# A change to a kernel

A Trainium2 kernel in raw Bass. Each change is traced through the code before it is run; then its result is given, and at the end why.

## The inputs

From the reference program:

~~~python
D_MODEL = 1024
BATCH = 1
SEQ = 512
DEPTH = 1
CHUNK = 64
HEAD_DIM = 64
CONV_GROUPS = 8
CONV_DIM = CONV_GROUPS * HEAD_DIM
RWKV_HEADS = 8
RWKV_DIM = RWKV_HEADS * HEAD_DIM
MIX_DIM = CONV_DIM + RWKV_DIM
CONV_K = 3
DECAY_RANK = 64
ICLR_RANK = 64
GATE_RANK = 160
D_FF = 2816
RWKV_COLS = 3 * RWKV_DIM + DECAY_RANK + ICLR_RANK + GATE_RANK
IN_COLS = 3 * CONV_DIM + RWKV_COLS
RMS_EPS = 1e-6
GN_EPS = HEAD_DIM * 1e-5
DEPTH_2 = 2
Q_BLOCK = 128
EPS = 1e-6
GLA_HEADS = 4
GLA_DK = 64
GLA_DV = 128
GLA_RANK = 16
GLA_TAU = 16.0
DSA_HEADS = 4
DSA_HD = 128
IDX_HEADS = 8
IDX_HD = 64
TOPK_MAX = 256
DIFF_HEADS = 4
DIFF_HD = 64
BR_W = 512
N_BRANCH = 3
N_IN = int(sum(SIZES))
SPLIT_AT = [int(s) for s in np.cumsum(SIZES)[:-1]]
F32 = jnp.float32
_drawn_inputs = setup_inputs
def setup_inputs(seed=0):
    out = dict(first_inputs(seed))
    for name, value in second_inputs(seed + 1).items():
        if name != "x":
            out[name + "_2"] = value
    return out
def setup_inputs(seed=0):
    import zlib
    import numpy as np
    out = dict(_drawn_inputs(seed))
    spreads = {}
    factors = {'w2': 2.688,
     'a0': 2.822,
     'k_k': 5.236,
     'k_a': 4.63,
     'lnx_w': 5.042,
     'lnx_b': 7.663,
     'post_mix_g': 2.888,
     'pre_ffn_g': 2.881,
     'ffn_conv_b': 4.502,
     'post_ffn_g': 4.039,
     'norm_g_2': 3.809,
     'gla_ba_2': 3.949,
     'gla_norm_g_2': 8.0,
     'dsa_qn_g_2': 8.0,
     'dsa_kn_g_2': 8.0,
     'diff_qn_g_2': 8.0,
     'diff_kn_g_2': 8.0,
     'diff_lq1_2': 4.373,
     'diff_lk1_2': 8.0,
     'diff_lq2_2': 3.369,
     'diff_lk2_2': 8.0}
    for name, (base, spread) in spreads.items():
        noise = np.random.default_rng([zlib.crc32(name.encode()), seed]).standard_normal(out[name].shape)
        drawn = base * np.exp(spread * noise) if base else spread * noise
        out[name] = __import__('jax').numpy.asarray(drawn.astype(out[name].dtype))
    for name, factor in factors.items():
        out[name] = (out[name] * factor).astype(out[name].dtype)
    return out
~~~

## The kernel

This version passes the check below. Parts that the changes do not touch are left out, as marked.

~~~python
import concourse.bass as bass
from concourse import mybir
F32 = mybir.dt.float32
F32R = mybir.dt.float32r
ALU = mybir.AluOpType
ACT = mybir.ActivationFunctionType
AX_X = mybir.AxisListType.X
P = 128
T = 512
D = 1024
TT = T // P
KT = D // P
# ... lines 13 to 16 left out
BR = 512
JT = BR // P
GN_EPS = 64 * 1e-5
DECAY = 0.6065306597126334
RS = 32
# ... lines 22 to 28 stand in the diff
    at, out = 0, {}
    for name, n in sizes:
        out[name] = at
        at += n
    return out, at
# ... lines 34 to 39 left out
class Panel:
    def __init__(self, name, pieces, kt, tokens, k0):
# ... lines 42 to 45 left out
        self.tokens = tokens
        self.w = sum(c[2] for c in pieces)
SHARED = ("seam", "w raw", "w hi half", "w hi", "w lo half", "w lo part", "w lo", "w used")
class Steps:
    def __init__(self, known=None):
        self.known = known
        self.found = {}
        self.moved = {}
class Engine:
    def __init__(self, steps, name, eng, sems):
        self.steps, self.name, self.eng, self.sems = steps, name, eng, sems
        self.done = sems.get(name)
        self.n, self.covered, self.stage = 0, {}, None
    def key(self, step):
        return step if self.stage is None or step[0] in SHARED else (self.stage, step)
    def counted(self, step):
        self.n += 1
        step = self.key(step)
        assert step not in self.steps.found, step
        self.steps.found[step] = (self.name, self.n)
    def alias(self, step, same):
        self.steps.found[self.key(step)] = self.steps.found[self.key(same)]
    def moved(self, step, name, dmas):
        self.steps.moved[name] = self.steps.moved.get(name, 0) + 16 * dmas
        step = self.key(step)
        assert step not in self.steps.found, step
        self.steps.found[step] = (name, self.steps.moved[name])
    def at(self, step):
        known = self.steps.known
        return known.found[self.key(step)][1] if known else 0
    def before(self, stage, step):
        known = self.steps.known
        return known.found[step if stage is None else (stage, step)][1] if known else 0
    def point(self, step):
        known = self.steps.known
        return self.sems[known.found[self.key(step)][0] if known else "pe"], self.at(step)
    def so_far(self):
        return self.n if self.steps.known else 0
    def wait_ge(self, sem, value):
        if self.covered.get(sem.name, 0) < value:
            self.covered[sem.name] = value
            self.eng.wait_ge(sem, value)
def lay_out(nc, A):
# ... lines 89 to 92 left out
        at = [start]
# ... lines 94 to 102 left out
    take, at = area(BASE)
# ... lines 104 to 126 left out
    take, at = area(m.arena)
# ... lines 128 to 135 left out
    m.APR = take("a_r", [P, 2, JT, T])
# ... lines 137 to 139 left out
    m.Vt = take("v_tokens", [P, TT, BR])
# ... lines 141 to 143 left out
    m.yT = take("y_feats", [P, JT, T])
# ... lines 145 to 150 left out
    m.S = take("state", [P, 2, JT, CK])
    m.stmp = take("state_tmp", [P, JT, CK])
# ... lines 153 to 157 left out
    take, at = area(shared)
# ... lines 159 to 182 left out
    take, at = area(m.low_at)
# ... lines 184 to 188 left out
    take, at = area(shared)
    bt_at = at[0]
    m.BT = [take("b_tokens0", [P, JT, P])]
    m.KT = take("k_tokens", [P, JT, P])
# ... lines 193 to 198 left out
    m.BT.append(place("b_tokens1", [P, JT, P], F32, inv_at + 8 * JT * CK))
    m.rhs = place("chunk_rhs", [P, JT, CK], F32, step_at)
    take, at = area(m.low_at)
    rb_at = at[0]
    m.RB = [take("scores_r_b0", [P, 2 * JT, CK]), place("scores_r_b1", [P, 2 * JT, CK], F32, inv_at)]
    ak_at = at[0]
    m.AK = take("scores_a_k", [P, 2 * JT, CK])
    m.Ti.append(place("inverse_step1", [P, 2, 2, JT, CK // 2], F32, at[0]))
    m.RK = take("scores_r_k", [P, 2 * JT, CK])
# ... lines 208 to 212 left out
    m.sa = place("chunk_sa", [P, BR], F32, ab_at)
    assert at[0] <= m.low_at + 4 * (JT * T + BR + T)
    take, at = area(m.APR_at)
# ... lines 216 to 226 left out
    take, at = area(m.arena)
# ... lines 228 to 233 left out
    take, at = area(m.arena)
# ... lines 235 to 252 left out
    step(q.affine_select(out=m.ident[:, :], in_=m.ident[:, :], compare_op=ALU.not_equal, fill=1.0, base=0,
                         pattern=[[-1, P]], channel_multiplier=1), "ident")
# ... lines 255 to 271 left out
        step(q.affine_select(out=m.smask_w[:, i, :], in_=m.smask_w[:, i, :], compare_op=ALU.is_ge if i else ALU.is_gt,
                        fill=0.0, base=0, pattern=[[1, P]], channel_multiplier=-1), ("table 15", i))
# ... lines 274 to 280 left out
        step(q.affine_select(out=v, in_=v, compare_op=ALU.is_ge, fill=0.0, base=-b,
                               pattern=[[-2 * b, P // (2 * b)], [0, b]], channel_multiplier=1), ("table 17", b))
    for v, b in lower:
        step(q.affine_select(out=v, in_=v, compare_op=ALU.is_ge, fill=0.0, base=2 * b - 1,
                               pattern=[[2 * b, P // (2 * b)], [0, b]], channel_multiplier=-1), ("table 18", b))
# ... lines 286 to 293 left out
def split_hi(act, m, g, n):
# ... lines 295 to 298 left out
    act.eng.activation(m.wh[:, g % 2, 0:n], m.raw[:, g % 2, 0:n], ACT.Copy).then_inc(act.done, 1)
    act.counted(("w hi", g))
def split_hi_halves(act, m, g, n):
# ... lines 302 to 304 left out
    for half in range(2):
        c = slice(n // 2 * half, n // 2 * (half + 1))
        act.wait_ge(act.done, act.so_far())
        act.eng.activation(m.wh[:, g % 2, c], m.raw[:, g % 2, c], ACT.Copy).then_inc(act.done, 1)
        act.counted(("w hi", g) if half else ("w hi half", g))
def split_hi_half(act, m, g, n, half):
# ... lines 311 to 314 left out
    act.eng.activation(m.wh[:, g % 2, c], m.raw[:, g % 2, c], ACT.Copy).then_inc(act.done, 1)
# ... lines 316 to 324 left out
def split_lo_part(eng, m, g, n, part, parts):
    c = slice(n // parts * part, n // parts * (part + 1))
    eng.wait_ge(eng.done, eng.so_far())
    eng.wait_ge(eng.sems["act"], eng.at(("w hi half", g) if 2 * part < parts else ("w hi", g)))
# ... lines 329 to 337 left out
def spare_hi(act, first, g, i):
# ... lines 339 to 341 left out
    act.eng.activation(hi[:, :], raw[:, :], ACT.Copy).then_inc(act.done, 1)
# ... lines 343 to 352 left out
    def key(self, step, *t):
        return ("seam", self.name, step) + t
# ... lines 355 to 376 left out
def seam_hi(act, m, seam, t):
    for q in range(2):
        act.wait_ge(act.done, act.so_far())
        act.wait_ge(act.sems["pe"], act.at(seam.key("turn", t, q)))
        act.eng.activation(m.hH[:, 4 * q:4 * q + 4, P * t:P * t + P],
                           m.PS[:, seam.bank(t, q), :].rearrange("p (a b) -> p a b", a=4), ACT.Copy).then_inc(act.done, 1)
        act.counted(seam.key("hi", t, q))
def seam_lo(dve, m, seam, t):
    for q in range(2):
        h = slice(4 * q, 4 * q + 4), slice(P * t, P * t + P)
# ... lines 387 to 433 left out
def quarter_sums(pe, m, out, kind, x, begin, end):
    for j in range(4):
        q = slice(RS * j, RS * j + RS)
        last = pe.eng.matmul(out[q, :], m.ind[:, kind, q], x[:, j, :], start=begin, stop=end, skip_group_check=True)
    return last
def quarter_spread(pe, m, kind, outs):
    for r in (m.rnH, m.rnL):
        for step, j, out in outs:
            q = slice(RS * j, RS * j + RS)
# ... lines 443 to 459 left out
class Banks:
    def __init__(self, pe):
        self.pe, self.reader = pe, {}
    def use(self, bank, reader):
        if bank in self.reader:
            owner, value = self.reader[bank]
            self.pe.wait_ge(self.pe.sems[owner], value)
        known = self.pe.steps.known
        self.reader[bank] = known.found[self.pe.key(reader)] if known else ("pe", 0)
def turn(pe, m, banks, step, bank, reader, blocks, rows=P, at=0):
    banks.use(bank, reader)
    m.bank[pe.key(step)] = bank
    for i, b in enumerate(blocks):
        n = b.shape[1]
        last = pe.eng.transpose(m.PS[0:n, bank, rows * i:rows * i + rows], b, m.ident[at:at + rows, at:at + rows])
    last.then_inc(pe.done, 1)
    pe.counted(step)
def project(pe, m, w, x, out, kt=KT, ks=None, opens=True):
    for k in range(kt) if ks is None else ks:
        for i, (a, b) in enumerate(((w[0], x[0]), (w[0], x[1]), (w[1], x[0]))):
            last = pe.eng.matmul(out, a(k), b(k), start=(opens and k == 0 and i == 0), stop=(k == kt - 1 and i == 2),
                                 skip_group_check=ks is not None)
    return last
def mixer(m, A, done, sems, seam):
    pe_done, act_done, dve_done, pool_done = (done[n] for n in ("pe", "act", "dve", "pool"))
    PS = m.PS
# ... lines 486 to 506 left out
    for p0, mu, dst in ((2, "mu_k", m.BK[:, 1]), (4, "mu_r", m.APR[:, 1]), (6, "mu_v", m.vq[:, :])):
# ... lines 508 to 511 left out
    def tok(s):
        return slice(CK * s, CK * s + CK)
# ... lines 514 to 527 left out
    def sync(E):
# ... lines 529 to 532 left out
        for p in range(NP):
# ... lines 534 to 549 left out
                        w_loaded[g % 2], 16)
            E.moved(("w raw", g), f"w_loaded{g % 2}", 2)
            if p == NP - 1:
                E.wait_ge(pe_done, E.at(("score 23 mm", TT - 1)))
                E.wait_ge(pe_done, E.at(("score 1 mm", TT - 1)))
# ... lines 555 to 561 stand in the diff
                                     up[:, :, DFF * h + P * i:DFF * h + P * i + P]).then_inc(up_loaded[i], 16)
                    E.moved(("w raw", NP + i), f"up_loaded{i}", 2)
                E.wait_ge(dve_done, E.at(("mix", TT - 1)))
                for t in range(TT):
                    sp.dma_start(m.x[:, t, :], A["x"][0, P * t:P * t + P, :]).then_inc(x_loaded[t], 16)
# ... lines 567 to 573 left out
    def tensor(E, banks):
        pe = E.eng
        aux = [0]
        def aux_bank(reader):
            b = 4 + aux[0] % 4
            aux[0] += 1
            banks.use(b, reader)
            return b
        def turned(step, reader, blocks, rows=P):
            b = 4 + aux[0] % 4
            aux[0] += 1
            turn(E, m, banks, step, b, reader, blocks, rows)
        def one(step, reader, lhsT, rhs):
            b = aux_bank(reader)
# ... lines 588 to 590 left out
        def panel(p, only=None):
            E.wait_ge(*E.point(("w lo", p)))
            H, L = view(m.wh, p), view(m.wl, p)
            for i in range((panels[p][2] + P - 1) // P):
# ... lines 595 to 597 left out
                b, c = 2 * (p % 2) + i, slice(P * i, P * i + n)
                banks.use(b, ("evac", p, i))
# ... lines 600 to 616 left out
        for j in range(4):
            banks.use(4 + j, ("n1", "lo", j))
# ... lines 619 to 630 left out
        c0 = slice(0, P), slice(P, 2 * P)
        for i in range(2):
            banks.use(i, ("evac", 0, i))
        banks.use(2, ("evac", 1, 0))
        E.wait_ge(act_done, E.at(("w hi half", FIRST)))
        for k in range(KT):
# ... lines 637 to 639 left out
            for i in range(2):
                pe.matmul(PS[:, i, :], H0[:, k, c0[i]], m.hH[:, k, :], start=k == 0, stop=False, skip_group_check=True)
            E.wait_ge(dve_done, E.at(("n1", "lo", k)))
            for i in range(2):
                pe.matmul(PS[:, i, :], H0[:, k, c0[i]], m.hL[:, k, :], start=False, stop=False, skip_group_check=True)
# ... lines 645 to 648 left out
        for k in range(KT):
            for x in (m.hH, m.hL):
                pe.matmul(PS[0:32, 2, :], H1[:, k, :], x[:, k, :], start=k == 0 and x is m.hH, stop=False,
                          skip_group_check=True)
        E.wait_ge(dve_done, E.at(("w lo", FIRST)))
        for i in range(2):
            for k in range(KT):
                last = pe.matmul(PS[:, i, :], L0[:, k, c0[i]], m.hH[:, k, :], start=False, stop=k == KT - 1,
                                 skip_group_check=True)
# ... lines 658 to 661 left out
        for k in range(KT):
            last = pe.matmul(PS[0:32, 2, :], L1[:, k, :], m.hH[:, k, :], start=False, stop=k == KT - 1,
                             skip_group_check=True)
# ... lines 665 to 677 left out
        panel(3, only=1)
        panel(4, only=0)
# ... lines 680 to 683 left out
        panel(4, only=1)
        panel(5, only=0)
# ... lines 686 to 692 left out
        panel(5, only=1)
# ... lines 694 to 698 left out
        panel(CONV, only=0)
# ... lines 700 to 702 left out
        panel(CONV, only=1)
        def turn_v(c):
            E.wait_ge(dve_done, E.at(("q", NZ - 1)))
            turn(E, m, banks, ("turn v", c), (1, 1, 4, 5)[c], ("v tokens", c), [m.vq[:, j, P * c:P * c + P] for j in range(JT)])
        def y_mean(t, b):
            E.wait_ge(dve_done, E.at(("y", 2 * t + 1)))
            banks.use(b, ("y centred", t))
            m.bank[E.key(("y mean", t))] = b
            pe.matmul(PS[:, b, :], m.bd[:, :], m.yT[:, :, P * t:P * t + P], start=True, stop=True).then_inc(pe_done, 1)
            E.counted(("y mean", t))
        def y_sums(t, b):
            E.wait_ge(act_done, E.at(("y sq", t)))
            banks.use(b, ("y var", t))
# ... lines 716 to 718 left out
        def y_spread(t, b):
            E.wait_ge(dve_done, E.at(("y rstd", t)))
            E.wait_ge(act_done, E.at(("spread rows", JT - 1)))
            banks.use(b, ("y scaled", t))
# ... lines 723 to 729 left out
        def fill(slot):
            steps = fill_steps[slot]
            what, t = Y_AT.get(slot, (None, 0))
            if what == "spread":
                y_spread(t, 1 - bank(*steps[0][0:2]))
            for p, i, k in steps:
                if k == 0:
                    E.wait_ge(*E.point(("w lo", p)))
                    banks.use(bank(p, i), ("evac", p, i))
                c = slice(P * i, P * i + P)
# ... lines 740 to 747 left out
            if what == "mean":
                y_mean(t, 1 - bank(*steps[-1][0:2]))
            if what == "sums":
                y_sums(t, 1 - bank(*steps[-1][0:2]))
        def out_part(q, t, ks):
            p, tt, k0 = NPROJ + q, slice(P * t, P * t + P), JT * (q // 2)
# ... lines 754 to 757 left out
        def out_mm(q, t):
            E.wait_ge(dve_done, E.at(("mix lo", q // 2, t)))
            if q < 2:
                banks.use(2 * t + q, seam.key("post out", t))
# ... lines 762 to 771 left out
        four = [(0, 0), (1, 1), (0, 1), (1, 0)]
        def half(x, l):
            return first_half(x, l)[:, 0, :, :]
        def scores_ab(c, b):
            for e in range(2):
                banks.use(b + e, ("AB", c))
            for j in range(JT):
                for d, e in four:
                    tt = tok(2 * c + d)
                    pe.matmul(PS[tok(d), b + e, CK * j:CK * j + CK], m.BK[tok(e), 0, j, tt], m.APR[tok(e), 0, j, tt],
                              start=True, stop=True)
            for j in range(JT):
                for d, e in four:
                    at = CK * (2 * c + d)
                    last = pe.matmul(PS[tok(d), b + e, 256 + CK // 2 * j:256 + CK // 2 * (j + 1)],
                                     m.APR[tok(e), 0, j, at:at + CK], m.BK[tok(e), 0, j, at:at + CK:2],
# ... lines 788 to 790 left out
        def scores_1(c, b):
            for e in range(2):
                banks.use(b + e, ("RB", c))
            for j in range(JT):
                for d, e in four:
                    tt = tok(2 * c + d)
                    last = pe.matmul(PS[tok(d), b + e, CK * j:CK * j + CK], m.BK[tok(e), 0, j, tt],
                                     m.APR[tok(e), 1, j, tt], start=True, stop=True)
            last.then_inc(pe_done, 1)
            E.counted(("score 1 mm", c))
        def scores_23(c, b):
            for e in range(2):
                banks.use(b + e, ("RK", c))
            for j in range(JT):
                for d, e in four:
                    tt = tok(2 * c + d)
                    last = pe.matmul(PS[tok(d), b + e, P * j:P * j + P], m.BK[tok(e), 1, j, tt],
                                     m.APR[tok(e), :, j, tt], start=True, stop=True)
            last.then_inc(pe_done, 1)
            E.counted(("score 23 mm", c))
        def turn_bk(c, q, b):
            turn(E, m, banks, ("turn bk", c, q), b, ("bk tokens", c, q),
                 [m.BK[:, q, j, P * c:P * c + P] for j in range(JT)])
        def turn_x(c, l):
            b = (6, 7, 1, 0)[c]
            banks.use(b, ("XT", c, l))
# ... lines 817 to 822 left out
        def level(u, l, b):
# ... lines 824 to 827 left out
            for d in range(2):
                banks.use(b + d, ("T", u, l))
            for i in range(2 * JT):
                for d, e in four:
                    o = PS[tok(e), b + d, CK // 2 * i:CK // 2 * (i + 1)].rearrange("p (n i) -> p n i", i=1 << l)
                    last = pe.matmul(o, m.AB[2 * u + i // JT][tok(d), JT * e + i % JT, :],
                                     half(m.X[u][tok(d), i, e:e + 1, :], l), start=True, stop=True)
            last.then_inc(pe_done, 1)
            E.counted(("NX", u, l))
        def update(u, l, b):
            E.wait_ge(dve_done, E.at(("T", u, l)))
            for e in range(2):
                banks.use(b + e, ("X", u, l))
            for i in range(2 * JT):
                c, j = 2 * u + i // JT, i % JT
                if j == 0:
                    E.wait_ge(act_done, E.at(("XT", c, l)))
                for d, e in four:
                    last = pe.matmul(PS[tok(d), b + e, CK // 2 * i:CK // 2 * (i + 1)], m.XT[c][tok(e), 2 * j + d, :],
# ... lines 847 to 946 stand in the diff
            scores_ab(c, 2 + 2 * c)
        turn_v(0)
        fill(("i", 0))
        scores_ab(3, 2)
# ... lines 951 to 963 left out
            E.wait_ge(dve_done, E.at(("X", c // 2, LEVELS - 1)))
            turn_x(c, LEVELS)
        scores_23(0, 2)
        scores_1(0, 4)
# ... lines 968 to 992 stand in the diff
                    turn_bk(c + 1, q, TB + q)
            if ahead:
                scores_1(c + 1, TB)
            fill((s, 2))
        s = 2 * TT - 1
        state_rhs(s)
        y_mean(TT - 2, SB)
# ... lines 1000 to 1002 left out
        y_sums(TT - 2, SB)
# ... lines 1004 to 1018 left out
    def scalar(E):
# ... lines 1020 to 1054 left out
        act.activation(m.wh[:, FIRST, 0:half], m.raw[:, FIRST, 0:half], ACT.Copy).then_inc(act_done, 1)
        E.counted(("w hi half", FIRST))
        E.wait_ge(dve_done, E.at("params"))
        for j in range(KT):
            E.wait_ge(act_done, E.so_far())
            E.wait_ge(pe_done, E.at(("n1", "turn", j)))
            act.activation(m.hH[:, j, :], PS[:, 4 + j % 4, :], ACT.Copy, scale=col("pre_mix", j)).then_inc(act_done, 1)
# ... lines 1062 to 1064 left out
        act.activation(m.w1H[:, :, :], m.w1[:, :, :], ACT.Copy).then_inc(act_done, 1)
        E.counted("w1 hi")
        for i in range(2):
            E.wait_ge(act_done, E.so_far())
            E.wait_ge(pe_done, E.at("turn ind"))
            act.activation(m.indT[:, 2 * i:2 * i + 2, :].rearrange("p a b -> p (a b)"),
                           PS[:, m.bank[E.key("turn ind")], 2 * P * i:2 * P * i + 2 * P], ACT.Copy,
# ... lines 1072 to 1085 left out
        def shifted(n):
            nonlocal z
            for z in range(z, z + n):
# ... lines 1089 to 1094 left out
                act.activation(m.zs[0:rows, z % 2, 1:T + 1], PS[0:rows, bank(p, i), :], ACT.Copy,
# ... lines 1096 to 1138 left out
        for j in range(JT):
            E.wait_ge(act_done, E.so_far())
            E.wait_ge(dve_done, E.at(("kk", j)))
            act.activation(m.sq[:, j, :], m.APR[:, 0, j, :], ACT.Square).then_inc(act_done, 1)
# ... lines 1143 to 1154 left out
        def gates(j0):
            for j in (j0, j0 + 1):
                E.wait_ge(act_done, E.so_far())
                E.wait_ge(pe_done, E.at(("gate", j)))
                act.activation(m.gate[:, j, :], PS[:, m.bank[E.key(("gate", j))], :], ACT.Copy).then_inc(act_done, 1)
# ... lines 1160 to 1166 left out
        def evacuate(p, i):
            E.wait_ge(act_done, E.so_far())
            E.wait_ge(pe_done, E.at(("panel", p, i)))
            act.activation(m.gB[:, i, :], PS[:, bank(p, i), :], ACT.Copy).then_inc(act_done, 1)
# ... lines 1171 to 1175 left out
        def v_tokens(c):
            E.wait_ge(act_done, E.so_far())
            E.wait_ge(pe_done, E.at(("turn v", c)))
            act.activation(m.Vt[:, c, :], PS[:, m.bank[E.key(("turn v", c))], :], ACT.Copy).then_inc(act_done, 1)
            E.counted(("v tokens", c))
        def y_square(t):
            E.wait_ge(act_done, E.so_far())
            E.wait_ge(dve_done, E.at(("y centred", t)))
            act.activation(m.ysq[:, :, :], m.yT[:, :, P * t:P * t + P], ACT.Square).then_inc(act_done, 1)
# ... lines 1185 to 1190 left out
        def mix_hi(kind, part, t0, t1):
            tt, src = slice(P * t0, P * t1), (m.ya, m.yT)[kind]
# ... lines 1193 to 1195 left out
            act.activation(m.hH[:, JT * kind:JT * kind + JT, tt], src[:, :, tt], ACT.Copy).then_inc(act_done, 1)
            E.counted(("mix hi", kind, part))
# ... lines 1198 to 1210 left out
        def spread_rows():
            E.wait_ge(act_done, E.so_far())
            E.wait_ge(pe_done, E.at(("rn spread", JT - 1)))
            act.activation(m.spreadY[:, :, :].rearrange("p j n -> p (j n)"), m.rnH[:, :].bitcast(F32), ACT.Copy,
# ... lines 1215 to 1217 left out
            for j in range(JT):
                q = slice(RS * j, RS * j + RS)
                act.activation(m.spreadY[q, j, :], m.indT[q, HALF_Q, :].bitcast(F32), ACT.Copy).then_inc(act_done, 1)
                E.counted(("spread rows", j))
        def gate_scaled(j):
            E.wait_ge(act_done, E.so_far())
            E.wait_ge(dve_done, E.at(("bonus gated", j)))
            act.activation(m.gate[:, j, :], m.gate[:, j, :], ACT.Copy, scale=col("lnx_w", j)).then_inc(act_done, 1)
            E.counted(("gate scaled", j))
        def odd_ident(u):
            E.wait_ge(act_done, E.so_far())
            x = m.id64[:, 1:CK:2]
            act.activation(m.X[u][:, :, :, 1:CK:2].rearrange("p a e n -> p (a e) n"),
                           bass.AP(tensor=x.tensor, offset=x.offset, ap=[x.ap[0], [0, 4 * JT], x.ap[1]]),
                           ACT.Copy).then_inc(act_done, 1)
            E.counted(("X odd", u))
        def bk_tokens(c, q):
            E.wait_ge(act_done, E.so_far())
            E.wait_ge(pe_done, E.at(("turn bk", c, q)))
            dst = m.KT if q else m.BT[c % 2]
            act.activation(dst[:, :, :].rearrange("p j n -> p (j n)"), PS[:, m.bank[E.key(("turn bk", c, q))], :],
                           ACT.Copy).then_inc(act_done, 1)
            E.counted(("bk tokens", c, q))
        def inverse_t(c, l):
            E.wait_ge(act_done, E.so_far())
            E.wait_ge(pe_done, E.at(("XT mm", c, l)))
# ... lines 1244 to 1255 stand in the diff
            E.wait_ge(pe_done, E.at(("sa mm", s)))
            act.activation(m.sa[tok(d), :].rearrange("p (a n) -> p a n", a=2), PS[tok(d), TB:TB + 2, 0:256],
                           ACT.Copy).then_inc(act_done, 1)
            E.counted(("sa", s))
# ... lines 1260 to 1267 stand in the diff
            for p in ended:
                for part in range(2):
                    split_hi_half(E, m, p + 2, KT * PW, part)
        E.wait_ge(dve_done, E.at(("q", NZ - 1)))
        v_tokens(0)
# ... lines 1273 to 1280 left out
            for c in range(TT):
                inverse_t(c, l)
            if l == 2:
                spread_rows()
        for q in range(2):
# ... lines 1286 to 1292 stand in the diff
            y_state(s)
            hi_halves(panel_ends((s, 0)))
            gates_out((s, 1))
            y_parts((s, 1))
            if d == 0 and c < TT - 1:
# ... lines 1298 to 1302 left out
            gates_out((s, 2))
            y_parts((s, 2))
            for f in (0, 2):
                for j in GATED_AT.get((s, f), ()):
# ... lines 1307 to 1313 stand in the diff
        y_square(TT - 2)
        mix_hi(0, 1, 1, 2)
        mix_hi(0, 2, 2, 4)
        split_hi_half(E, m, NPROJ + 1, KT * PW, 0)
# ... lines 1318 to 1329 left out
    def vector(E):
# ... lines 1331 to 1339 left out
        for g in range(2):
# ... lines 1341 to 1345 left out
            for step, c in (("xn a", slice(0, D // 2)), ("xn", slice(D // 2, D))):
# ... lines 1347 to 1359 left out
        def first_lo(h):
            c = slice(half * h, half * h + half)
# ... lines 1362 to 1389 left out
        def shifted(n):
            nonlocal z
            for _ in range(n):
# ... lines 1393 to 1401 left out
                if p in (2, 3):
                    j = z - 4
                    E.wait_ge(dve_done, E.so_far())
                    dve.tensor_scalar(m.APR[:, 0, j, :], m.BK[:, 1, j, :], col("k_k", j), None,
# ... lines 1406 to 1416 left out
        def bonus_in(j):
            E.wait_ge(dve_done, E.so_far())
            dve.scalar_tensor_tensor(m.sq[:, j, :], m.BK[:, 1, j, :], col("r_k", j), m.APR[:, 1, j, :], ALU.mult,
# ... lines 1420 to 1436 left out
        def prep_rk(j):
# ... lines 1438 to 1443 left out
            dve.tensor_tensor(r(m.APR[:, 1, j, :]), r(m.APR[:, 1, j, :]), Ep[:, :, 1:CK + 1], ALU.mult)
            dve.tensor_tensor(r(m.BK[:, 1, j, :]), r(m.BK[:, 1, j, :]), Em[:, :, 1:CK + 1], ALU.mult).then_inc(dve_done, 1)
            E.counted(("prep rk", j))
        def kk_normed(j):
            E.wait_ge(dve_done, E.so_far())
            E.wait_ge(pe_done, E.at(("rn spread", j)))
            dve.tensor_tensor(m.APR[:, 0, j, :], PS[:, m.bank[E.key(("rn spread", j))], :], m.APR[:, 0, j, :],
                              ALU.mult).then_inc(dve_done, 1)
            E.counted(("kkn", j))
        def prep(j):
            E.wait_ge(dve_done, E.so_far())
            dve.tensor_tensor(m.BK[:, 0, j, :], m.BK[:, 0, j, :], m.APR[:, 0, j, :], ALU.mult).then_inc(dve_done, 1)
            E.counted(("kk a", j))
            E.wait_ge(dve_done, E.so_far())
            dve.tensor_tensor(r(m.APR[:, 0, j, :]), r(m.APR[:, 0, j, :]), m.Ep[j][:, :, 0:CK], ALU.mult)
# ... lines 1459 to 1519 left out
        dve.memset(m.S[:, 0, :, :], 0.0).then_inc(dve_done, 1)
        E.counted("S 0")
# ... lines 1522 to 1546 left out
        def y_tile(t):
            return m.yT[:, :, P * t:P * t + P]
# ... lines 1549 to 1599 left out
        def mix_lo(kind, part, t0, t1, tiles):
            tt, src = slice(P * t0, P * t1), (m.ya, m.yT)[kind]
            k = slice(JT * kind, JT * kind + JT)
            E.wait_ge(dve_done, E.so_far())
            E.wait_ge(act_done, E.at(("mix hi", kind, part)))
            dve.tensor_tensor(m.hL[:, k, tt], src[:, :, tt], m.hH[:, k, tt].bitcast(F32),
                              ALU.subtract).then_inc(dve_done, 1)
            E.counted(("mix lo part", kind, part))
            for t in tiles:
                E.alias(("mix lo", kind, t), ("mix lo part", kind, part))
# ... lines 1610 to 1659 left out
        def scores_1(c, b):
            E.wait_ge(dve_done, E.so_far())
            E.wait_ge(pe_done, E.at(("score 1 mm", c)))
            dve.tensor_tensor(pairs(m.RB[c % 2][:, :, :]), heads(PS[:, b:b + 2, 0:256]), over_heads(m.smask[:, 1, :]),
                              ALU.mult).then_inc(dve_done, 1)
            E.counted(("RB", c))
        def scores_23(c, b):
            E.wait_ge(dve_done, E.so_far())
            E.wait_ge(pe_done, E.at(("score 23 mm", c)))
            for i, (name, dst) in enumerate((("AK", m.AK), ("RK", m.RK))):
# ... lines 1670 to 1684 left out
            E.wait_ge(pe_done, E.at(("dX", u, l)))
            x = m.X[u][:, :, :, :].rearrange("p a e (n h i) -> p a e n h i", h=2, i=i)[:, :, :, :, 0, :]
            dve.tensor_tensor(x, PS[:, b:b + 2, 0:256].rearrange("p e (a n i) -> p a e n i", a=2 * JT, i=i), x,
                              ALU.add).then_inc(dve_done, 1)
            E.counted(("X", u, l))
# ... lines 1690 to 1704 stand in the diff
            E.wait_ge(pe_done, E.at(("y state mm", s)))
            dve.tensor_tensor(m.S[:, 1 - s % 2, :, :], m.stmp[:, :, :],
                              m.fac[:, :, s:s + 1].to_broadcast([P, JT, CK]), ALU.mult).then_inc(dve_done, 1)
            E.counted(("S", s))
        def y_out(s):
# ... lines 1710 to 1717 stand in the diff
            first_level(c, 2 + 2 * (c % 3))
        for n in range(3):
            ready(("i", n))
            from_products(("i", n))
        for l in range(1, LEVELS):
# ... lines 1723 to 1730 left out
        for s in range(2 * TT - 1):
            c, d = divmod(s, 2)
            ahead = d == 1 and c < TT - 1
            rhs_out(s)
            if ahead:
                scores_23(c + 1, TB)
# ... lines 1737 to 1743 left out
            if ahead:
                scores_1(c + 1, TB)
# ... lines 1746 to 1779 left out
def ffn(m, A, done, sems, seam, after, base):
    pe_done, act_done, dve_done, pool_done = (done[n] for n in ("pe", "act", "dve", "pool"))
    PS = m.PS
# ... lines 1783 to 1824 left out
    def tensor(E, banks):
        pe = E.eng
        def up(p, i, tt, last):
# ... lines 1828 to 1830 left out
            c, b = slice(P * i, P * i + P), 2 * (p % 2) + i
            if tt.start == 0:
                banks.use(b, ("conv", p, i))
# ... lines 1834 to 1840 left out
        for half in range(2):
            for q in range(2):
                E.wait_ge(dve_done, E.at(seam.key("lo", 2 * half + q, 1)))
            tt = slice(PW * half, PW * half + PW)
# ... lines 1845 to 1851 left out
        for p in range(2, FT):
            E.wait_ge(dve_done, E.at(("w lo", base + p)))
            for i in range(2):
                up(p, i, slice(0, T), True)
        def down(kk, t, k):
            H, L = dn_view(m.wh, kk % 2), dn_view(m.wl, kk % 2)
            tt = slice(P * t, P * t + P)
            for n in range(2):
                cc = slice(T * n, T * n + T)
                if kk == 0 and k == 0:
                    banks.use(2 * t + n, after.key("post out", t))
                for i, (g, w) in enumerate(((m.gH, H), (m.gL, H), (m.gH, L))):
                    last = pe.matmul(PS[:, 2 * t + n, :], g[:, kk % 2, k, tt], w[:, k, cc],
                                     start=(kk == 0 and k == 0 and i == 0), stop=(kk == DN - 1 and k == 1 and i == 2),
                                     skip_group_check=True)
# ... lines 1867 to 1890 left out
    def scalar(E):
# ... lines 1892 to 1904 left out
        def split_third(p):
# ... lines 1906 to 1908 left out
            act.activation(m.wh[:, p % 2, :], m.raw[:, p % 2, :], ACT.Copy).then_inc(act_done, 1)
# ... lines 1910 to 1922 left out
        for kk in range(2, DN):
# ... lines 1924 to 1928 left out
            act.activation(m.gH[:, kk % 2, :, :], m.G[:, 2 * kk:2 * kk + 2, :], ACT.Copy).then_inc(act_done, 1)
# ... lines 1930 to 1995 left out
COL, N_IN = numbered(_WIDTHS)
# ... lines 1997 to 2008 left out
    at = [m.arena]
# ... lines 2010 to 2064 left out
    at[0], end = m.fcol_at, at[0]
# ... lines 2066 to 2074 left out
def layer(m, A, out, done, sems, l, base, seam, after):
    pe_done, act_done, dve_done, pool_done = (done[n] for n in ("pe", "act", "dve", "pool"))
    PS = m.PS
# ... lines 2078 to 2081 left out
    def add(name, pieces, kt=KT, tokens=False, k0=0):
# ... lines 2083 to 2101 left out
    bq, bk, bv, bz = full("bq", 2), full("bk", 2), token_pair("bv", "w_in_2", COL["bv"]), full("bz", 2)
# ... lines 2103 to 2156 left out
        at = P * sum(range(2, i + 1))
# ... lines 2158 to 2236 left out
    def tensor(E, banks):
# ... lines 2238 to 2242 left out
        def panel(p, only=None, half=None):
# ... lines 2244 to 2343 left out
        def values(u, pf):
            h, i = units[u]
            E.wait_ge(act_done, E.at((pf + "pt", u)))
            o = start((pf + "pv", u), 7, (pf + "out", u))
            for k in range(i + 1):
                last = pe.matmul(o[:, 0:P], m.V[:, k, P * h:P * h + P], m.PT[:, u % 2, P * k:P * k + P],
                                 start=(k == 0), stop=(k == i))
            last.then_inc(pe_done, 1)
            E.counted((pf + "pv", u))
# ... lines 2353 to 2422 left out
        for f in range(2):
            o = [start(("o", 2 * f + e), 4 + 2 * f + e, ("gla sq", 2 * f + e)) for e in range(2)]
            E.wait_ge(dve_done, E.at(("S", f, CH - 1)))
# ... lines 2426 to 2452 left out
        panel(mergeA, only=0)
# ... lines 2454 to 2485 left out
        panel(mergeC, only=0)
# ... lines 2487 to 2521 left out
    def scalar(E):
        act = E.eng
        def high(p):
            if p < NP:
# ... lines 2526 to 2528 left out
                act.activation(m.wh[:, (base + p) % 2, 0:size(p)], m.raw[:, (base + p) % 2, 0:size(p)],
                               ACT.Copy).then_inc(act_done, 1)
                E.counted(("w hi", base + p))
        def evac(p, i):
# ... lines 2533 to 2537 left out
            if p == lows:
                act.activation(m.ikf[0:64, :], PS[0:64, b, :], ACT.Copy).then_inc(act_done, 1)
                E.counted("ik low")
                act.activation(m.ikf[64:P, :], PS[0:64, b, :], ACT.Copy).then_inc(act_done, 1)
# ... lines 2542 to 2597 left out
        def probs_t(u, pf):
# ... lines 2599 to 2604 left out
            act.activation(m.PT[:, u % 2, 0:vis], PS[:, 6, 0:vis], ACT.Copy).then_inc(act_done, 1)
            E.counted((pf + "pt", u))
        def head_out(u, pf):
# ... lines 2608 to 2610 left out
            act.activation(m.O[:, h, P * i:P * i + P], PS[:, 7, 0:P], ACT.Copy).then_inc(act_done, 1)
# ... lines 2612 to 2623 left out
        def branch_hi(tag, ready):
            for h in range(NH):
                E.wait_ge(act_done, E.so_far())
                E.wait_ge(dve_done, E.at((ready, h)))
                act.activation(m.yH[:, h, :], m.O[:, h, :], ACT.Copy).then_inc(act_done, 1)
                E.counted((tag, h))
        def token_evac(p):
            for t in order(p):
                E.wait_ge(act_done, E.so_far())
                E.wait_ge(pe_done, E.at(("Lpanel", p, t)))
                act.activation(tokdst[p][:, t, :], PS[:, bank(p, t), :], ACT.Copy).then_inc(act_done, 1)
# ... lines 2635 to 2714 left out
        for h in range(NH):
            E.wait_ge(act_done, E.so_far())
            E.wait_ge(pe_done, E.at(("o", h)))
            act.activation(m.O[:, h, :], PS[:, 4 + h, :], ACT.Copy, scale=lname("gla")).then_inc(act_done, 1)
# ... lines 2719 to 2800 left out
        def merged_hi(j):
            E.wait_ge(act_done, E.so_far())
            E.wait_ge(dve_done, E.at(("gated", mergeB, j)))
            act.activation(m.hH[:, j, :], m.mg[:, j, :], ACT.Copy).then_inc(act_done, 1)
# ... lines 2805 to 3192 left out
    m.PS = nc.alloc_psum_tensor("psum", [P, 8, T], F32)
    m.bank = {}
# ... lines 3195 to 3238 left out
def kernel(**inputs):
# ... lines 3240 to 3243 left out
    def write(known):
# ... lines 3245 to 3251 left out
        steps = Steps(known)
        program(nc, A, out, steps)
        return nc, arrays, steps
    _, _, known = write(None)
# ... lines 3256 to 3258 left out
~~~

## The check

Each version is built for the chip and then run in the instruction-level simulator with its race detector on. The run must end, and the outputs must be finite and agree with the reference within bounds. A version can fail by a data race, a semaphore race, a deadlock, NaN or inf, wrong values, a read of memory that it has not written, or a refusal by the build. The simulator fills memory that was never written with NaN and refuses most reads of bytes that still belong to an earlier tile. The race detector takes semaphore waits and drains, with what follows from them, as order. Queue order serves between TensorE's matmuls and transposes, except in the row-tile case below; on another engine it does not order a compute instruction's write after an earlier compute instruction's read, whatever the distance. It also counts as data races, when nothing orders them, two engines on one PSUM bank and 32-partition quadrant, reads included; two matmuls from different row tiles of one tiling mode into one bank and quadrant; and two Pool instructions in which different Q7 cores both read or both write the same 16 partitions, the cores being counted from each operand's start partition. A wait on an engine's compute instruction covers its earlier compute instructions. Most reads of SBUF or PSUM bytes last written under another tensor's name are refused, padding included.

## Change 1, to the kernel above

~~~diff
--- before.py
+++ after.py
@@ -22,7 +22,7 @@
 HALF_Q, HALF_K, ALL_Q, ALL_K = range(4)
 LEVELS = 6
 CK = 64
-TB, SB, YB, KR = 2, 4, 5, 6
+TB, SB, KR = 2, 4, 6
 DFF = 2816
 FT = DFF // P
 def numbered(sizes):
@@ -555,7 +555,7 @@
                 E.wait_ge(pe_done, E.at(("turn bk", TT - 1, 1)))
                 for i in range(2):
                     if i:
-                        E.wait_ge(pe_done, E.at(("y mm", 2 * TT - 1)))
+                        E.wait_ge(pe_done, E.at(("state mm", 2 * TT - 1)))
                     up = A["w_up"][0].rearrange("(k q) n -> q k n", q=P)
                     for h in range(2):
                         sp.dma_start(m.first_up[i][0][:, :].rearrange("p (k n) -> p k n", k=KT)[:, :, P * h:P * h + P],
@@ -847,100 +847,79 @@
                                      m.Ti[u][tok(e), d, i // JT, j, :], start=True, stop=True)
             last.then_inc(pe_done, 1)
             E.counted(("dX", u, l))
-        def kav(c, d):
-            if d == 0:
-                E.wait_ge(dve_done, E.at(("AK", c)))
-                E.wait_ge(act_done, E.at(("v tokens", c)))
-                for e in range(2):
-                    banks.use(KR + e, ("rhs", 2 * c + 1, e))
-            else:
-                E.wait_ge(pe_done, E.at(("kav mm", c, 0)))
+        def kav(c):
+            E.wait_ge(dve_done, E.at(("AK", c)))
+            E.wait_ge(act_done, E.at(("v tokens", c)))
+            banks.use(KR, ("y state", 2 * c + 1, 1))
+            banks.use(KR + 1, ("rhs", 2 * c + 1))
             for j in range(JT):
-                for e in range(2):
-                    last = pe.matmul(PS[tok(e), KR + e, 256 * d + CK * j:256 * d + CK * j + CK],
-                                     m.AK[tok(d), JT * e + j, :], m.Vt[tok(d), c, CK * (2 * j + e):CK * (2 * j + e) + CK],
-                                     start=(d == 0 and j == 0), stop=False, skip_group_check=True)
+                for d, e in four:
+                    last = pe.matmul(PS[tok(e), KR + d, CK * j:CK * j + CK], m.AK[tok(d), JT * e + j, :],
+                                     m.Vt[tok(d), c, CK * (2 * j + e):CK * (2 * j + e) + CK], start=(j == 0), stop=False,
+                                     skip_group_check=True)
             last.then_inc(pe_done, 1)
-            E.counted(("kav mm", c, d))
+            E.counted(("kav mm", c))
         def state_rhs(s):
             d = s % 2
-            E.wait_ge(pe_done, E.at(("kav mm", s // 2, 1)))
+            E.wait_ge(pe_done, E.at(("kav mm", s // 2)))
             E.wait_ge(dve_done, E.at(("S", s - 1) if s else "S 0"))
             for j in range(JT):
                 for e in range(2):
-                    last = pe.matmul(PS[tok(e), KR + e, 256 * d + CK * j:256 * d + CK * j + CK],
-                                     m.APR[tok(e), 0, j, tok(s)], m.S[tok(e), s % 2, j, :], start=False, stop=True,
+                    last = pe.matmul(PS[tok(e), KR + d, CK * j:CK * j + CK], m.APR[tok(e), 0, j, tok(s)],
+                                     m.S[tok(e), s % 2, j, :], start=False, stop=True, skip_group_check=True)
+                for e in range(2):
+                    state = pe.matmul(PS[tok(1 - e), KR + 1 - d, 256 + CK * j:256 + CK * j + CK], m.S[tok(e), s % 2, j, :],
+                                      m.APR[tok(e), 1, j, tok(s)], start=False, stop=True, skip_group_check=True)
+            last.then_inc(pe_done, 1)
+            E.counted(("rhs mm", s))
+            state.then_inc(pe_done, 1)
+            E.counted(("y state mm", s))
+        def values(c):
+            E.wait_ge(dve_done, E.at(("RK", c)))
+            for q in range(2):
+                E.wait_ge(act_done, E.at(("bk tokens", c, q)))
+            for d in range(2):
+                banks.use(SB + d, ("y", 2 * c + d))
+            for j in range(JT):
+                v = lambda d, e: m.Vt[tok(d), c, CK * (2 * j + e):CK * (2 * j + e) + CK]
+                for d, e in four:
+                    if 2 * c + d < 2 * TT - 1:
+                        pe.matmul(PS[tok(e), SB + d, CK * j:CK * j + CK], m.KT[tok(d), j, tok(e)], v(d, e),
+                                  start=(j == 0), stop=False, skip_group_check=True)
+                for d, e in four:
+                    last = pe.matmul(PS[tok(e), SB + d, 256 + CK * j:256 + CK * j + CK], v(d, e),
+                                     m.RK[tok(d), JT * e + j, :], start=(j == 0 and 2 * c + d == 2 * TT - 1), stop=False,
                                      skip_group_check=True)
             last.then_inc(pe_done, 1)
-            E.counted(("rhs mm", s))
-        def values(c, step):
-            if step == 0:
-                E.wait_ge(dve_done, E.at(("RK", c)))
-                for q in range(2):
-                    E.wait_ge(act_done, E.at(("bk tokens", c, q)))
-                banks.use(SB, ("S add", 2 * c))
-                banks.use(YB, ("y", 2 * c))
-            else:
-                E.wait_ge(pe_done, E.at(("values mm", c, 0)))
-            for j in range(JT):
-                for e in range(2):
-                    d = step
-                    v = [m.Vt[tok(i), c, CK * (2 * j + e):CK * (2 * j + e) + CK] for i in range(2)]
-                    if 2 * c + d < 2 * TT - 1:
-                        pe.matmul(PS[tok(e), SB, 256 * d + CK * j:256 * d + CK * j + CK], m.KT[tok(d), j, tok(e)], v[d],
-                                  start=(step == 0 and j == 0), stop=False, skip_group_check=True)
-                    d = 1 - step
-                    last = pe.matmul(PS[tok(e), YB, 256 * d + CK * j:256 * d + CK * j + CK], v[d],
-                                     m.RK[tok(d), JT * e + j, :], start=(step == 0 and j == 0), stop=False,
-                                     skip_group_check=True)
-            last.then_inc(pe_done, 1)
-            E.counted(("values mm", c, step))
+            E.counted(("values mm", c))
         def state_sa(s):
             c, d = divmod(s, 2)
             E.wait_ge(act_done, E.at(("XT", c, LEVELS)))
-            E.wait_ge(dve_done, E.at(("rhs", s, 0)))
-            E.wait_ge(act_done, E.at(("rhs", s, 1)))
+            E.wait_ge(dve_done, E.at(("rhs", s)))
             for e in range(2):
                 banks.use(TB + e, ("sa", s))
-            for j in range(JT):
-                for e in range(2):
-                    last = pe.matmul(PS[tok(e), TB + e, 256 + CK * j:256 + CK * j + CK], m.S[tok(e), s % 2, j, :],
-                                     m.APR[tok(e), 1, j, tok(s)], start=True, stop=True)
-            last.then_inc(pe_done, 1)
-            E.counted(("y state mm", s))
             for j in range(JT):
                 for e in range(2):
                     last = pe.matmul(PS[tok(d), TB + e, CK * j:CK * j + CK], m.XT[c][tok(e), 2 * j + d, :],
                                      m.rhs[tok(e), j, :], start=True, stop=True)
             last.then_inc(pe_done, 1)
             E.counted(("sa mm", s))
-            for e in range(2):
-                banks.reader[TB + e] = E.steps.known.found[E.key(("y state", s, e))] if E.steps.known else ("pe", 0)
         def state_out(s):
             c, d = divmod(s, 2)
-            E.wait_ge(pe_done, E.at(("values mm", c, 1)))
+            E.wait_ge(pe_done, E.at(("values mm", c)))
             E.wait_ge(act_done, E.at(("sa", s)))
             sa = lambda j, e: m.sa[tok(d), CK * (JT * e + j):CK * (JT * e + j) + CK]
+            for j in range(JT):
+                for e in range(2):
+                    last = pe.matmul(PS[tok(e), SB + d, 256 + CK * j:256 + CK * j + CK], sa(j, e),
+                                     m.RB[c % 2][tok(d), JT * e + j, :], start=False, stop=True, skip_group_check=True)
             if s < 2 * TT - 1:
-                if d:
-                    E.wait_ge(dve_done, E.at(("S add", s - 1)))
                 for j in range(JT):
                     for e in range(2):
-                        last = pe.matmul(PS[tok(e), SB, 256 * d + CK * j:256 * d + CK * j + CK],
-                                         m.BT[c % 2][tok(d), j, tok(e)], sa(j, e), start=False, stop=True,
-                                         skip_group_check=True)
-                last.then_inc(pe_done, 1)
-                E.counted(("S mm", s))
-                banks.reader[SB] = E.steps.known.found[E.key(("S add", s))] if E.steps.known else ("pe", 0)
-            if d:
-                E.wait_ge(dve_done, E.at(("y", s - 1)))
-            for j in range(JT):
-                for e in range(2):
-                    last = pe.matmul(PS[tok(e), YB, 256 * d + CK * j:256 * d + CK * j + CK], sa(j, e),
-                                     m.RB[c % 2][tok(d), JT * e + j, :], start=False, stop=True, skip_group_check=True)
+                        last = pe.matmul(PS[tok(e), SB + d, CK * j:CK * j + CK], m.BT[c % 2][tok(d), j, tok(e)], sa(j, e),
+                                         start=False, stop=True, skip_group_check=True)
             last.then_inc(pe_done, 1)
-            E.counted(("y mm", s))
-            banks.reader[YB] = E.steps.known.found[E.key(("y", s))] if E.steps.known else ("pe", 0)
+            E.counted(("state mm", s))
         for before in [("prep", j) for j in range(JT)]:
             E.wait_ge(*E.point(before))
         for c in range(3):
@@ -968,25 +947,20 @@
         fill(("i", 3))
         turn_bk(0, 0, TB)
         turn_bk(0, 1, TB + 1)
-        kav(0, 0)
-        kav(0, 1)
+        kav(0)
         for s in range(2 * TT - 1):
             c, d = divmod(s, 2)
             ahead = d == 1 and c < TT - 1
             state_rhs(s)
             if d == 0:
-                values(c, 0)
+                values(c)
             if ahead:
                 scores_23(c + 1, TB)
             fill((s, 0))
-            if d == 0:
-                values(c, 1)
             state_sa(s)
-            if ahead:
-                kav(c + 1, 0)
             fill((s, 1))
             if ahead:
-                kav(c + 1, 1)
+                kav(c + 1)
             state_out(s)
             if d == 0 and c < TT - 1:
                 for q in range(2):
@@ -1244,12 +1218,6 @@
             act.activation(m.XT[c][:, :, :].rearrange("p h n -> p (h n)"), PS[:, m.bank[E.key(("XT mm", c, l))], :],
                            ACT.Copy).then_inc(act_done, 1)
             E.counted(("XT", c, l))
-        def rhs_out(s):
-            E.wait_ge(act_done, E.so_far())
-            E.wait_ge(pe_done, E.at(("rhs mm", s)))
-            act.activation(m.rhs[64:P, :, :], PS[64:P, KR + 1, 256 * (s % 2):256 * (s % 2) + 256].rearrange(
-                "p (j n) -> p j n", j=JT), ACT.Copy).then_inc(act_done, 1)
-            E.counted(("rhs", s, 1))
         def state_sa(s):
             d = s % 2
             E.wait_ge(act_done, E.so_far())
@@ -1260,8 +1228,9 @@
         def y_state(s):
             for e in range(2):
                 E.wait_ge(act_done, E.so_far())
-                E.wait_ge(pe_done, E.at(("sa mm", s)))
-                act.activation(m.yT[tok(e), :, tok(s)], PS[tok(e), TB + e, 256:512].rearrange("p (j n) -> p j n", j=JT),
+                E.wait_ge(pe_done, E.at(("y state mm", s)))
+                act.activation(m.yT[tok(e), :, tok(s)],
+                               PS[tok(1 - e), KR + 1 - s % 2, 256:512].rearrange("p (j n) -> p j n", j=JT),
                                ACT.Copy).then_inc(act_done, 1)
                 E.counted(("y state", s, e))
         def hi_halves(ended):
@@ -1286,7 +1255,6 @@
             bk_tokens(0, q)
         for s in range(2 * TT - 1):
             c, d = divmod(s, 2)
-            rhs_out(s)
             gates_out((s, 0))
             y_parts((s, 0))
             state_sa(s)
@@ -1307,7 +1275,6 @@
                     gate_scaled(j)
             hi_halves(panel_ends((s, 2)))
         s = 2 * TT - 1
-        rhs_out(s)
         mix_hi(0, 0, 0, 1)
         state_sa(s)
         y_state(s)
@@ -1690,15 +1657,13 @@
         def rhs_out(s):
             E.wait_ge(dve_done, E.so_far())
             E.wait_ge(pe_done, E.at(("rhs mm", s)))
-            dve.tensor_copy(m.rhs[0:64, :, :], PS[0:64, KR, 256 * (s % 2):256 * (s % 2) + 256].rearrange(
-                "p (j n) -> p j n", j=JT)).then_inc(dve_done, 1)
-            E.counted(("rhs", s, 0))
-        def part(s):
-            return slice(256 * (s % 2), 256 * (s % 2) + 256)
+            dve.tensor_copy(m.rhs[:, :, :], PS[:, KR + s % 2, 0:256].rearrange("p (j n) -> p j n", j=JT)).then_inc(
+                dve_done, 1)
+            E.counted(("rhs", s))
         def state_next(s):
             E.wait_ge(dve_done, E.so_far())
-            E.wait_ge(pe_done, E.at(("S mm", s)))
-            dve.tensor_tensor(m.stmp[:, :, :], PS[:, SB, part(s)].rearrange("p (j n) -> p j n", j=JT),
+            E.wait_ge(pe_done, E.at(("state mm", s)))
+            dve.tensor_tensor(m.stmp[:, :, :], PS[:, SB + s % 2, 0:256].rearrange("p (j n) -> p j n", j=JT),
                               m.S[:, s % 2, :, :], ALU.add).then_inc(dve_done, 1)
             E.counted(("S add", s))
             E.wait_ge(dve_done, E.so_far())
@@ -1710,8 +1675,9 @@
             y = m.yT[:, :, tok(s)]
             E.wait_ge(dve_done, E.so_far())
             E.wait_ge(act_done, E.at(("y state", s, 1)))
-            E.wait_ge(pe_done, E.at(("y mm", s)))
-            dve.tensor_tensor(y, PS[:, YB, part(s)].rearrange("p (j n) -> p j n", j=JT), y, ALU.add).then_inc(dve_done, 1)
+            E.wait_ge(pe_done, E.at(("state mm", s)))
+            dve.tensor_tensor(y, PS[:, SB + s % 2, 256:512].rearrange("p (j n) -> p j n", j=JT), y,
+                              ALU.add).then_inc(dve_done, 1)
             E.counted(("y", s))
         E.wait_ge(pool_done, E.at(("masks", 1, LEVELS - 1)))
         for c in range(TT):
~~~

### Trace

1. Hunks in order.
 - Constants: `YB` goes. `TB=2`, `SB=4`, `KR=6` each now stand for a pair of banks.
 - DMA: the second `first_up` load waits on `state mm` 7 instead of `y mm` 7.
 - PE `kav`, `state_rhs`, `values`, `state_sa`, `state_out`: banks are indexed by d (half-chunk) instead of e (head) or column half. The y-state product moves from banks 2/3 to bank `KR+1-d`, columns 256:512, partitions `tok(1-e)`.
 - PE loop: one `kav` and one `values` per chunk.
 - ACT: `rhs_out` goes. `y_state` reads `KR+1-s%2` and waits on `y state mm`.
 - DVE: `rhs_out` copies all 128 partitions of `KR+d`. `state_next` and `y_out` read `SB+d` and wait on `state mm`.

2. Accumulation bits in `kav(c)`. With j=0, `start` is set for (d,e) = (0,0), (1,1), (0,1), (1,0). These write bank 6 low, 7 high, 6 high and 7 low, so each bank × half is cleared exactly once. `state_rhs(2c)` then accumulates in bank 6 columns 0:256 and writes y-state into bank 7 columns 256:512, where the bits are clear, so it overwrites. `state_rhs(2c+1)` mirrors this. The Trainium skill's PSUM page says a matmul without the first flag overwrites where the bit is clear, and that the flag clears the whole bank on the written quadrants. Values are sound.

3. Accumulation bits in `values(c)`. Bank `SB+d` is cleared by the KT matmul at j=0 in each half, and RK then overwrites columns 256:512. For c=3, d=1 the KT product is skipped (7 < 7 is false) and RK carries `start` at j=0. `state_out(7)` then adds only to columns 256:512, since its BT loop is skipped too. Closed.

4. Row tiles. `kav` writes bank `KR+d` with row tile d; `state_rhs` writes it with row tile e. The line `E.wait_ge(pe_done, E.at(("kav mm", s // 2)))` separates them. Within one `state_rhs`, bank `KR+d` half e and bank `KR+1-d` half 1-e each see only row tile e. Between s=2c and 2c+1 the row tile of bank 7 half 0 changes from 1 to 0. The wait on `("S", s - 1)` goes through DVE to `state mm`, which is later on PE than `y state mm`. Closed. `values` and `state_out` both use row tile d in bank `SB+d`. Closed.

5. Increment order in `state_rhs`. `last` is the rhs matmul at j=3, e=1; `state` is the later y-state matmul at j=3, e=1. The counts are taken in that same order, and matmuls complete in order. rhs is complete at its count, and the y-state matmul still in flight writes the other bank. Closed.

6. Legality of `y_state`: ACT reads PSUM `tok(1-e)` and writes SBUF `tok(e)`. The kernel already has `act.activation(m.ikf[64:P, :], PS[0:64, b, :], ...)`, the same 64-partition shift. `rhs_out` on DVE has one PSUM input. Legal.

7. Reuse of SB banks. `values(c+1)` waits through `banks.use(SB + d, ("y", ...))` for y(2c) and y(2c+1). The `S add` reads precede S(2c+1), which `state_rhs(2c+2)` awaited beforehand. In between, `state_out(2c+1)` writes bank 5 while DVE may read bank 4. Closed. `y_mean(TT-2, SB)` takes bank 4 after y(6), while half-chunk 7 lives in bank 5. Closed.

8. Reuse of TB banks. ACT no longer reads y-state there, so `("sa", s)` is the last reader. `turn_bk`, `scores_23`, `state_sa` and `scores_1` each pass through `banks.use`. Closed.

9. Reuse of KR across chunks. `kav(c+1)` waits for `("y state", 2c+1, 1)` on bank 6 and `("rhs", 2c+1)` on bank 7. The ACT wait also covers the earlier y_state(2c). The AK rewrite by DVE waits on `score 23 mm` c+1, later on PE than `kav(c)`. Closed.

10. Reuse of KR inside one chunk. Bank 6: DVE reads it in `rhs_out(2c)`; `state_rhs(2c+1)` then writes y-state there. S(2c) is a later DVE instruction than rhs(2c), so the wait on S covers the read. Closed for bank 6.

11. Bank 7, c=0. `state_rhs(0)` writes y-state in bank 7; ACT `y_state(0)` reads `PS[tok(1-e), 7, 256:512]`. Then `state_rhs(1)` writes rhs into `PS[tok(e), 7, ...]`. Does anything order that write after the ACT read? `state_rhs` has no `banks.use`. Its waits are `kav mm` 0, a PE step, and `("S", 0)`, a DVE step.

12. What S(0) implies. `state_next(0)` waits on `state mm` 0 and `y state mm` 0, both PE. `state_out(0)` waits on `("sa", 0)` from ACT. In the ACT stream `state_sa(s)` comes before `y_state(s)`, so sa(0) says nothing about the y-state reads. `turn_bk(1, q, TB + q)` waits only on the TB reader, again sa(0). The old form set `banks.reader[TB + e]` to `("y state", s, e)`, so the next TB writer waited for it; that line is removed and no counterpart stands for bank 7 inside a chunk.

13. Other routes. `y_out(0)` on DVE waits on `("y state", 0, 1)`. If it ran before `state_next(0)`, S(0) would cover the reads; the DVE lines holding those two calls are left out. The definitions and the old PE order (S product before y product) suggest state first, without proving it. `fill((0, 1))` and `fill((0, 2))` wait on panel evacuations, but only when a panel piece begins; the tables are left out. Such a wait would have to fall in the right slot for all four chunks.

14. Middle and last trips. For s=2→3 the lines are the same. For s=6→7 even `turn_bk` is absent. So c=0..3 each have a PE write and an ACT read of bank 7, both halves, with no printed order between them. DVE `rhs_out(2c+1)` reading bank 7 beside ACT `y_state(2c)` has no printed order either, and the check counts reads as well. The columns differ, but the PSUM page warns that bank × quadrant decides, not the address.

15. Remaining places. `m.rhs` is rewritten after `rhs mm` s, which follows S(s-1) and so `sa mm` s-1. `y_state` still follows `state_sa` on ACT, so the yT write has at least its old wait on `sa mm`. The DMA wait on `state mm` 7 is the last of the chunk-loop products, as `y mm` 7 was. Closed.

16. Weighing: the numerics, flags and row tiles hold. The one gap is bank 7 within each chunk: ACT `y_state(2c)` against PE `state_rhs(2c+1)`. It is closed if unprinted DVE order puts `y_out` ahead of `state_next`, or a fill wait happens to cover it. The forecast is a data race on a PSUM bank, with real room for a pass on that hidden order.

Verdict before the run: it fails with a data race (chance of passing: 42 in 100).

### Result

The version failed with a data race.

~~~text
PsumBankConflict: PSUM bank conflict (core 0): PE WRITE(psum) and the earlier Activation READ(psum) both use PSUM bank 7, partitions 0-31, and nothing orders them: the earlier instruction is Activation instruction #134 and engine PE is only synchronized with Activation instructions through #132.
Prior Instruction I-11700 : ACT Activation wait:S[act_done]>=113 out=[dt.float32@y_feats_76_set+131072:[[2048, 64], [512, 4], [1, 64]]] in=[dt.float32@psum_set+3840:[[4096, 64], [1, 256]], 0, 1, 0] func=ActivationFunctionType.Copy  update:S[act_done]++1
Current Instruction I-2555 :  PE Matmult wait:S[dve_done]>=167 out=[dt.float32@psum_set+3584:[[4096, 64], [1, 64]]] in=[dt.float32@state_81_set+256:[[512, 64], [1, 64]], dt.float32@a_r_72_set+64:[[4096, 64], [1, 64]]] start_tensor_calc=False stop_tensor_calc=True tile_size=(64, 64) tile_position=(0, 0) 
~~~

## Trying a fix

Steps 11, 12 and 14 found this. Activation #134 is `y_state(0)`, e=1, reading offset 3840, bank 7 column 256; I-2555 is `state_rhs(1)`, writing 3584. PE knows Activation only through #132, likely `("sa", 0)`. Needed: a wait on `("y state", s - 1, 1)` for odd s.

~~~diff
--- before.py
+++ after.py
@@ -863,4 +863,6 @@
             d = s % 2
             E.wait_ge(pe_done, E.at(("kav mm", s // 2)))
+            if d:
+                E.wait_ge(act_done, E.at(("y state", s - 1, 1)))
             E.wait_ge(dve_done, E.at(("S", s - 1) if s else "S 0"))
             for j in range(JT):
~~~

The wait covers both halves of `y_state(s - 1)` before PE writes bank 7, and DVE `rhs_out(s)`, which waits for that product, follows them too. Even s is already covered by `kav`. No deadlock appears: the Activation reads need only products issued in earlier PE steps. No instruction is counted anew. The remaining risk is a second conflict in left-out lines, hidden because the first one stopped the run; the printed bank reuse looks closed. Chance of passing: 88 in 100.

The patched version passed the check.

The pass confirms that the added wait orders the bank 7 reads before `state_rhs` on odd s, and the check found no conflict left; the patched version was not run on a chip. The patch cures the fault. It keeps the new bank layout. PE now holds all products of `state_rhs` on odd s, the y-state ones into bank 6 included, until `y_state(s - 1)` has read bank 7. The printed scalar loop calls `y_state(s)` directly after `state_sa(s)`, so #133 and #134 are its two reads and #132 is `("sa", 0)`.

## Why change 1 failed

The rule that decides, in the check and on the Trainium skill's PSUM page, is bank × quadrant, not address: disjoint columns do not separate two engines. Before the change `banks.reader[TB + e]` held `("y state", s, e)`, so the next TB writer waited. After it, no wait puts the rhs products of `state_rhs(2c+1)` in bank 7 after the reads of that bank by `y_state(2c)`; the run shows this for c=0. By that page an overlap on the chip raises `PSUM_COLLISION`, and the reader mostly gets wrong data; whether this pair overlaps in time is not run.

The trace in hindsight. Steps 11 and 12 decided it. Step 1 is wrong to list `state_sa` among the functions whose banks now go by d: its product still goes to `TB + e`. Step 13 rested on left-out lines, the DVE order of `y_out` and `state_next` and the fill tables. The result settles that neither ordered the reads at c=0; the message reports no pair from the later chunks. Step 14's second gap, DVE `rhs_out(2c+1)` beside ACT `y_state(2c)`, is absent from the patched version: `rhs mm` now follows the y-state reads. Whether it stood in the failing version is not shown: `y_out(2c)` waits on `("y state", 2c, 1)`, and its place before or after `rhs_out(2c+1)` on DVE is in left-out lines.

To carry over. When a PSUM product moves into a bank that another step writes next, list every reader of that bank and quadrant on the other engines and find what orders each one before the write, be it a direct wait or one that follows through another engine. A wait on an engine's earlier instruction does not cover the read issued after it.
